# A change to a kernel

A Trainium2 kernel in raw Bass. Each change is traced through the code before it is run; then its result is given, and at the end why.

## The inputs

From the reference program:

~~~python
D_MODEL = 1024
BATCH = 1
SEQ = 512
DEPTH = 1
CHUNK = 64
HEAD_DIM = 64
D_A = 384
HEADS_A = D_A // HEAD_DIM
D_B = 256
HEADS_B = D_B // HEAD_DIM
D_C = 384
HEADS_C = D_C // HEAD_DIM
D_MIX = D_A + D_B + D_C
IN_COLS = 2 * D_A + 3 * D_B + 2 * D_C
CONV_A_WIDTH = 31
CONV_B_WIDTH = 3
SG_BLOCK = 128
PEER_HEADS = 8
D_KEY = 256
N_KEYS = 128
N_EXPERTS = N_KEYS * N_KEYS
TOPK = 16
PEER_BLOCK = 128
PLE_DIM = 256
EPS = 1e-6
D_MIX_2 = D_MODEL
SB_HEADS = 8
SB_HEAD_DIM = 64
SB_WIDTH = SB_HEADS * SB_HEAD_DIM
POOL_WINDOWS = (2, 4, 8, 16)
POOL_GROUPS = len(POOL_WINDOWS)
POOL_WIDTH = D_MIX_2 - SB_WIDTH
POOL_GROUP_DIM = POOL_WIDTH // POOL_GROUPS
IN_PROJ_COLS = 3 * SB_WIDTH + POOL_WIDTH
Q_BLOCK = 128
N_MEM = 256
MEM_HEADS = 4
MEM_HEAD_DIM = D_MODEL // MEM_HEADS
N_EXPERTS_2 = 32
TOP_K = 4
D_FF = D_MODEL
SWIGLU_LIMIT = 7.0
SWIGLU_ALPHA = 1.702
MOE_BLOCK = 128
RMS_EPS = 1e-5
_drawn_inputs = setup_inputs
def setup_inputs(seed=0):
    out = dict(first_inputs(seed))
    for name, value in second_inputs(seed + 1).items():
        if name != "x":
            out[name + "_2"] = value
    return out
def setup_inputs(seed=0):
    import zlib
    import numpy as np
    out = dict(_drawn_inputs(seed))
    spreads = {}
    factors = {'ln_c_b': 2.682,
     'g_mem_q_2': 2.695,
     'b_expert_in_2': 8.0,
     'b_expert_out_2': 8.0,
     'ln_a_b': 2.706,
     'g_ple': 2.695,
     'g_ffn': 3.083}
    for name, (base, spread) in spreads.items():
        noise = np.random.default_rng([zlib.crc32(name.encode()), seed]).standard_normal(out[name].shape)
        drawn = base * np.exp(spread * noise) if base else spread * noise
        out[name] = jnp.asarray(drawn.astype(out[name].dtype))
    for name, factor in factors.items():
        out[name] = (out[name] * factor).astype(out[name].dtype)
    return out
~~~

## The kernel

This version passes the check below. Parts that the changes do not touch are left out, as marked.

~~~python
from contextlib import ExitStack
from itertools import chain
import numpy as np
import concourse.bass as bass
from concourse import mybir
ALU = mybir.AluOpType
ACT = mybir.ActivationFunctionType
F32 = mybir.dt.float32
BF16 = mybir.dt.bfloat16
F16 = mybir.dt.float16
I32 = mybir.dt.int32
U32 = mybir.dt.uint32
AX = mybir.AxisListType.X
P = 128
S = 512
D = 1024
NT = S // P
# ... lines 18 to 20 left out
TA, TB, TC = D_A // P, D_B // P, D_C // P
# ... lines 22 to 25 left out
PH = 8
NK = 128
TOPK = 16
# ... lines 29 to 36 left out
NE = 32
EK = 4
FF = 1024
EPS1, EPS2 = 1e-6, 1e-5
# ... lines 41 to 47 stand in the diff
    return 64 + 32 * (p < 16) + 32 * (p < 3) + 32 * (p == NE - 1)
LONG = (3, 4, 5, 0, 6, 7, 8, 1, 9, 10, 11, 2, 12, 13, 14)
ORDER = [NE - 1] + [p for i, p in enumerate(LONG) for p in (p, 16 + i)]
ORDER.insert(NE - 2, 15)
# ... lines 52 to 92 left out
        self.at = {label: start + i + 1 for i, label in enumerate(self.labels)}
# ... lines 94 to 97 left out
def build(nc, t, out):
    ctx = ExitStack()
    with ctx:
        def sb(name, shape, dt=F32):
            return ctx.enter_context(nc.sbuf_tensor(name, shape, dt))
        def sem(name):
            return ctx.enter_context(nc.semaphore(name))
        arena = sb("arena", [P, 9 * CHUNK])
        wring = [arena[:, i * CHUNK:(i + 1) * CHUNK] for i in range(4)]
        tok = arena[:, 4 * CHUNK:5 * CHUNK].rearrange("p (t d) -> p t d", t=NT)
        X = arena[:, 5 * CHUNK:9 * CHUNK]
# ... lines 109 to 113 left out
        grow = sb("grow", [P, D])
        stat = sb("stat", [P, 128])
        bank = ctx.enter_context(nc.psum_tensor("banks", [P, 8, NC], F32))
        def const(name, lo=0, hi=None):
            o, w = _C[name]
            return cst[:, o + lo:o + (w if hi is None else hi)]
        def param(name, lo=0, hi=None):
            o, w = _Q[name]
            return par[:, o + lo:o + (w if hi is None else hi)]
        ident = const("ident")
# ... lines 124 to 129 stand in the diff
        pool_done = sem("pool_done")
        first_in = sem("first_in")
        param_in = sem("param_in")
        late_in = sem("late_in")
        rows_filled = sem("rows_filled")
        row_in = sem("row_in")
        chunk_in = [sem(f"chunk_in{i}") for i in range(4)]
        at = {"pe": 0, "dve": 0, "act": 0, "pool": 0, "late": 0, "row": 0}
        def steps(eng, labels):
            s = Steps(at[eng], labels)
            at[eng] = s.end()
            return s
# ... lines 142 to 149 left out
        nth = [place[0:i + 1].count(place[i]) for i in range(len(chunks))]
# ... lines 151 to 158 left out
        def over(x, n, p=P):
# ... lines 160 to 198 left out
            def add(self, eng, i, n):
                eng.wait_ge(pe_done, self.pe["p", i, n])
                hv = h[:, i, n * NC:(n + 1) * NC]
                nc.vector.tensor_tensor(hv, hv, bank[:, self.sums[i][n], :], ALU.add).then_inc(dve_done, 1)
# ... lines 203 to 214 left out
        def region(lo, n):
            return X[:, lo:lo + n]
# ... lines 217 to 236 left out
        VAL, GATE, BG, CG, XB, U = 0, TA, 2 * TA, 2 * TA + TB, 2 * TA + 2 * TB, 2 * TA + 3 * TB
# ... lines 238 to 240 left out
        ac = steps("act", [x for i in range(NT) for x in (("sq", i), ("sd", i))])
        pe = steps("pe", [("t", i, hf) for i in range(NT) for hf in range(2)])
        dvl = []
# ... lines 244 to 248 left out
        dv = steps("dve", dvl)
        with nc.Block() as block:
            @block.sync
            def _(sp):
                for i in range(NT):
                    sp.dma_start(h[:, i, :], t["x"][0][i * P:(i + 1) * P, :]).then_inc(x_in[i], 16)
                    if i == 0:
                        sp.dma_start(cst[:, :], t["consts"][:, :]).then_inc(first_in, 16)
                        sp.dma_start(par[:, :], t["params"][:, :]).then_inc(param_in, 16)
                load_chunk(sp, 0)
                load_chunk(sp, 1)
            @block.scalar
            def _(eng):
                for i in range(NT):
                    eng.wait_ge(x_in[i], 16)
                    nc.scalar.activation(tok[:, i, :], h[:, i, :], ACT.Square, accum_out=stat[:, i:i + 1]).then_inc(act_done, 1)
                    eng.wait_ge(act_done, ac["sq", i])
                    if i == 0:
                        eng.wait_ge(first_in, 16)
                    nc.scalar.activation(stat[:, 4 + i:5 + i], stat[:, i:i + 1], ACT.Sqrt, scale=1.0 / D,
                                         bias=const("eps", 0, 1)).then_inc(act_done, 1)
# ... lines 270 to 288 left out
            def _(eng):
                for i in range(NT):
                    eng.wait_ge(dve_done, dv["scale", i])
                    for hf in range(2):
                        for k in range(4):
                            kk = 4 * hf + k
                            mm = nc.tensor.transpose(bank[:, 2 * i + hf, k * P:(k + 1) * P], tok[:, i, kk * P:(kk + 1) * P], ident)
                        mm.then_inc(pe_done, 1)
# ... lines 297 to 303 left out
        VJ = 8 + NT - 1
        NJ = len(jobs)
# ... lines 306 to 311 left out
        dv = steps("dve", [("pad", c) for c in range(TA)] + [("glu", c) for c in range(TA)]
                   + [x for k in range(WA) for x in V_LN.get(k, []) + [("tap", k, c) for c in range(TA)]]
                   + [("am", 0), ("am", 1), ("ar", 0), ("as", 0), ("u1", 0), ("u2", 0)] + [("u1", 1, i) for i in range(TC)] + [("u2", 1)]
                   + [("ar", 1, 0), ("ar", 1, 1), ("as", 1, 0), ("ar", 1, 2), ("as", 1, 1), ("as", 1, 2)])
        ac = steps("act", [x for j in range(NJ) for x in [("z", j)] + (["vsq"] if j == VJ + 1 else [])
                           + (["vsd"] if j == VJ + 2 else [])] + [("asq", 0), ("asd", 0), ("asq", 1)]
                   + [("silu", 0, c) for c in range(TA)] + [("asd", 1, c) for c in range(TA)] + [("silu", 1, c) for c in range(TA)])
# ... lines 319 to 518 left out
        GK = PH * TOPK
        PAIR = 2
        HALF = P // 2
        BLOCK = P // 4
        HT = GK // 2
# ... lines 524 to 550 left out
        hot = region(o + 512, 2 * TOPK * TOPK)
# ... lines 552 to 599 left out
        for tt in range(NT):
# ... lines 601 to 670 left out
        for i, (pair, _, rest) in enumerate(Q_PAIRS):
# ... lines 672 to 733 left out
        row_at = at["row"]
        at["row"] += 32
        SCALE = (D // MH) ** -0.5
        W = 2 * P
        MU = KD * W
        TILES = [(0, 1), (2,), (3,)]
# ... lines 740 to 768 left out
        w_loaded = [sem(f"w_loaded{i}") for i in range(9)]
# ... lines 770 to 779 left out
        WS = [len(x) * P for x in TILES]
# ... lines 781 to 799 left out
        WIDTH = [[W, P], [P, P, P], [P, P, P, P]]
# ... lines 801 to 841 left out
        pel, acl, dvl, pol = [], [], [], []
# ... lines 843 to 1031 left out
        for tt in range(NT):
# ... lines 1033 to 1116 left out
        def mid_sp(sp):
# ... lines 1118 to 1130 left out
            for j, unit in enumerate(unit_order):
# ... lines 1132 to 1158 left out
                if unit == ("o2", LAST, 3):
                    fills = 0
                    any_rows = region(8192, 2 * D).rearrange("p (t d) -> p t d", t=2)
                    for i in range(OVER_AT, OVER_AT + NBO * 64, W):
                        sp.dma_start(y_dram[i:i + W, :].rearrange("(t p) d -> p t d", p=P), any_rows).then_inc(rows_filled, 16)
                        fills += 1
# ... lines 1165 to 1171 stand in the diff
                    sp.wait_ge(*when("pool", ("less", LAST, 3)))
                    router_loads(sp)
# ... lines 1174 to 1256 left out
        def early_pe(eng, s, mo=None):
# ... lines 1258 to 2230 left out
        R = region(o, NT * NE).rearrange("p (t e) -> p t e", t=NT)
        o += NT * NE
        rowhot_at = o
        rowhot = region(o, NT * EK * P // 2).bitcast(F16).rearrange("p (c r) -> p c r", c=NT * EK)
        o += NT * EK * P // 2
        poshot = region(o, NT * EK * NE // 2).bitcast(F16).rearrange("p (c b) -> p c b", c=NT * EK)
# ... lines 2237 to 2243 left out
        key, pos, cntf, cape, spare, nb2, bend2, bst2 = (region(o + i * NE, NE) for i in range(8))
        o += 8 * NE
        oge = region(o, NE * MAXO).rearrange("p (e j) -> p e j", e=NE)
        o += NE * MAXO
        NPAIR = NT * EK
        rsel, psel, caps, beyond, rowa, r2, r64, q2, b2sel, base1, base2, gap = (region(o + i * NPAIR, NPAIR) for i in range(12))
# ... lines 2250 to 2257 left out
        def small(lo, n, dt=F32, rows_=P):
            return extra[0:rows_, lo:lo + n] if dt == F32 else extra[0:rows_, lo:lo + n].bitcast(dt)
        gk = small(0, NPAIR)
        srow = small(16, NPAIR, I32)
        posf = small(32, NE)
        expert_at = small(64, NE, I32)
        slots = small(96, NE, I32)
# ... lines 2265 to 2272 stand in the diff
        xg = picked[:, 0:D]
        xT = work[:, 0:D].rearrange("p (k m) -> p k m", k=KD)
# ... lines 2275 to 2279 left out
        GB, UB, YB, HB, XB = (0, 2), (1, 3), (4, 3), (5, 0), 6
# ... lines 2281 to 2283 left out
        parts = [[(0, 64)] + ([(64, capacity(p) - 64)] if capacity(p) > 64 else []) for p in ORDER]
        pieces = [sum(nrows // 32 for x in parts[0:i] for _, nrows in x[1:]) for i in range(NE + 1)]
        seconds = [sum(len(x) - 1 for x in parts[0:i]) for i in range(NE + 1)]
        w_used = [sem(f"w_used{c}") for c in range(6)]
        rows_in = sem("rows_in")
        curs_ready = sem("curs_ready")
        pool_turn = sem("pool_turn")
        x_t = sem("x_t")
        x_e = sem("x_e")
        hot2_ready = sem("hot2_ready")
# ... lines 2294 to 2299 left out
        act_ok = [sem(f"act_ok{i}") for i in range(2)]
        h_t = [sem(f"h_t{i}") for i in range(2)]
        h_e = [sem(f"h_e{i}") for i in range(2)]
# ... lines 2303 to 2314 stand in the diff
            return 16 * ((6 * s + c) // 9 + 1)
        def after(eng, sem_, count):
            if not isinstance(count, int) or count > 0:
# ... lines 2318 to 2330 stand in the diff
            n = eng.value_load(live2[0:1, 0:1], min_val=0, max_val=NOVER)
            with eng.Fori(0, NBO // BATCH) as batch:
                with eng.If(batch * BATCH < n):
                    with eng.Fori(0, BATCH) as i:
# ... lines 2335 to 2340 left out
                    eng.nop()
            return n
# ... lines 2343 to 2349 stand in the diff
                        if s == 1:
                            sp.wait_ge(dve_done, dv["eati"])
                        e6 = sp.value_load(expert_at[0:1, p:p + 1], min_val=0, max_val=NE - 1) * 6
                    for c in ((0, 1, 3, 4, 2, 5) if s == 1 else range(6)):
# ... lines 2354 to 2360 left out
                        if i == 8:
                            sp.wait_ge(pe_done, pe["slots2"])
                            sp.wait_ge(dve_done, dv["gk"])
                        if i >= 9:
                            sp.wait_ge(w_used[(i - 9) % 6], (i - 9) // 6 + 1)
                        src = ew[c, :, :] if s == 0 else ew[bass.ds(e6 + c, 1), :, :].rearrange("o p n -> p (o n)")
                        sp.dma_start(slot(placed(s, c)), src).then_inc(w_loaded[placed(s, c)], 16)
# ... lines 2368 to 2397 stand in the diff
                    eng.sem_inc(pool_turn, 1)
# ... lines 2399 to 2405 stand in the diff
                for k in range(KD):
                    for tt in range(NT):
# ... lines 2408 to 2434 left out
                def transpose_rows(cap, i):
                    for k in range(4):
                        mm = nc.tensor.transpose(bank[:, XB + i, k * P:k * P + cap], xg[0:cap, (4 * i + k) * P:(4 * i + k + 1) * P],
                                                 ident[0:cap, 0:cap])
                    mm.then_inc(x_t, 1)
# ... lines 2440 to 2451 left out
                def out_of(i, nrows, c, w, ks=range(4)):
                    nj = 8 * nrows // P
                    hv = hT[i].rearrange("p (j m) -> p j m", j=4)
                    for k in ks:
                        kk = c % 2 * 4 + k
                        for tile, lo, width in tiles(nrows):
                            mm = nc.tensor.matmul(bank[tile, YB[i], 0:width], hv[:, kk % nj, kk // nj * nrows:(kk // nj + 1) * nrows],
                                                  w[:, k * D + lo:k * D + lo + width], start=kk == 0, stop=False, skip_group_check=True)
                    return mm
                def bias(b_, nrows, col, one_hot):
                    for tile, lo, width in tiles(nrows):
                        mm = nc.tensor.matmul(bank[tile, b_, 0:width], one_hot[:, 0:nrows], b3[:, col + lo:col + lo + width],
                                              start=False, stop=True, skip_group_check=True)
                    return mm
# ... lines 2466 to 2472 stand in the diff
                    last = len(parts[s]) - 1
                    eng.wait_ge(x_e, 2 * s + 2)
                    for c in range(4):
                        b_, col, done = ((GB, 0, gate_done), (UB, FF, up_done))[c // 2]
                        eng.wait_ge(w_loaded[placed(s, c)], loads(s, c))
# ... lines 2478 to 2489 left out
                        if s == 0 and c == 3:
                            eng.wait_ge(dve_done, dv["blkhot2"])
                            for c2 in range(NPAIR):
# ... lines 2493 to 2507 stand in the diff
                    after(eng, y_out[0], s)
                    eng.wait_ge(w_loaded[placed(s, 4)], loads(s, 4))
                    out_of(0, 64, 4, w[4], range(2))
                    eng.wait_ge(h_e[0], 2 * s + 2)
# ... lines 2512 to 2520 left out
                    if last == 0:
                        mm.then_inc(w_used[5], 1)
                    bias(YB[0], 64, 2 * FF, one_hot).then_inc(y_done[0], 1)
                    if last:
                        nrows = parts[s][1][1]
                        eng.wait_ge(h_e[1], pieces[s + 1])
# ... lines 2527 to 2557 stand in the diff
                nc.scalar.activation(tv[:, :, EK:2 * EK], tv[:, :, EK:2 * EK], ACT.Exp).then_inc(act_done, 1)
                def copy_rows(cap, count):
                    eng.wait_ge(x_t, count)
                    nc.scalar.activation(xT[:, 4:8, 0:cap], bank[:, XB + 1, :].rearrange("p (k m) -> p k m", k=4)[:, :, 0:cap],
                                         ACT.Copy).then_inc(x_e, 1)
                def sigmoid(i, nrows, nth):
                    width = D * nrows // P
                    eng.wait_ge(gate_ok[i], nth)
                    nc.scalar.activation(act_[i][:, 0:width], gsb_[i][:, 0:width], ACT.Sigmoid, scale=1.702).then_inc(sig_ok[i], 1)
# ... lines 2567 to 2605 stand in the diff
                    ins.then_inc(dve_done, 1)
                def copy_rows(cap, count):
                    eng.wait_ge(x_t, count)
                    nc.vector.tensor_copy(xT[:, 0:4, 0:cap], bank[:, XB, :].rearrange("p (k m) -> p k m", k=4)[:, :, 0:cap])\
                      .then_inc(x_e, 1)
# ... lines 2611 to 2618 left out
                V(nc.vector.tensor_copy(tok16, over(const("tok"), NE)))
# ... lines 2620 to 2675 left out
                def capacities(out, p_, n):
# ... lines 2677 to 2681 left out
                    eng.wait_ge(dve_done, dv["cap3", n])
                    V(nc.vector.tensor_scalar(out, out, 32.0, 64.0, ALU.mult, ALU.add))
                    eng.wait_ge(dve_done, dv["cap4", n])
                eng.wait_ge(dve_done, dv["psel"])
# ... lines 2686 to 2691 stand in the diff
                V(nc.vector.tensor_tensor(poshot, line(const("iota", 0, NE), NPAIR, NE), over(psel, NE), ALU.is_equal))
                eng.wait_ge(dve_done, dv["poseq"])
                ph4 = poshot.rearrange("p (t k) b -> p t (k b)", t=NT)
                V(nc.vector.tensor_tensor(ph4, ph4, over(const("tok"), EK * NE), ALU.mult))
# ... lines 2696 to 2703 left out
                eng.wait_ge(dve_done, dv["oge"])
                V(nc.vector.tensor_reduce(nb2, oge, AX, ALU.add))
                eng.wait_ge(dve_done, dv["nb2"])
                V(nc.vector.tensor_tensor_scan(out=bend2, data0=const("ones", 0, NE), data1=nb2, initial=0.0, op0=ALU.mult, op1=ALU.add))
# ... lines 2708 to 2713 stand in the diff
                V(nc.vector.tensor_reduce(b2sel, per_pair(oh2), AX, ALU.add))
                V(nc.vector.tensor_tensor(r2, rsel, caps, ALU.subtract))
                eng.wait_ge(dve_done, dv["r2"])
# ... lines 2717 to 2730 left out
                V(nc.vector.tensor_tensor(bh4, bh4, over(const("tok"), EK * NBO), ALU.mult))
# ... lines 2732 to 2755 left out
                def clip_gate(i, nrows, nth):
                    width = D * nrows // P
                    eng.wait_ge(gate_done[i], nth)
                    nc.vector.tensor_scalar(gsb_[i][:, 0:width], bank[:, GB[i], 0:width], 7.0, None, ALU.min).then_inc(gate_ok[i], 1)
                def gated(i, nrows, nth):
                    width = D * nrows // P
                    eng.wait_ge(sig_ok[i], nth)
                    nc.vector.tensor_tensor(act_[i][:, 0:width], act_[i][:, 0:width], gsb_[i][:, 0:width], ALU.mult).then_inc(mul_ok[i], 1)
                def activate(i, pieces, nth, before_, stored_before):
                    eng.wait_ge(up_done[i], nth)
                    eng.wait_ge(mul_ok[i], nth)
                    after(eng, y_st[i], stored_before)
                    for q in range(pieces):
                        u, a = piece(usb[i], q), piece(act_[i], q)
# ... lines 2770 to 2777 stand in the diff
                    for i, (_, nrows) in enumerate(parts[s]):
                        gated(i, nrows, nth[i])
                    if s == 0:
                        eng.wait_ge(pe_done, pe["slots2"])
                        V(nc.vector.tensor_scalar(slots2[:, 0:NBO], bank[0:64, HB[0], 0:NBO], float(S), None, ALU.add))
# ... lines 2783 to 2855 stand in the diff
    a = np.asarray(a)
    a = a.reshape(tiles, P, -1)
    return np.ascontiguousarray(a.transpose(1, 0, 2)).reshape(P, -1)
def kernel(**inputs):
# ... lines 2860 to 2864 left out
    parts = {
# ... lines 2866 to 2898 left out
~~~

## The check

Each version is built for the chip and then run in the instruction-level simulator with its race detector on. The run must end, and the outputs must be finite and agree with the reference within bounds. A version can fail by a data race, a semaphore race, a deadlock, NaN or inf, wrong values, a read of memory that it has not written, or a refusal by the build. The simulator fills memory that was never written with NaN and refuses most reads of bytes that still belong to an earlier tile. The race detector takes semaphore waits and drains, with what follows from them, as order. Queue order serves between TensorE's matmuls and transposes, except in the row-tile case below; on another engine it does not order a compute instruction's write after an earlier compute instruction's read, whatever the distance. It also counts as data races, when nothing orders them, two engines on one PSUM bank and 32-partition quadrant, reads included; two matmuls from different row tiles of one tiling mode into one bank and quadrant; and two Pool instructions in which different Q7 cores both read or both write the same 16 partitions, the cores being counted from each operand's start partition. A wait on an engine's compute instruction covers its earlier compute instructions. Most reads of SBUF or PSUM bytes last written under another tensor's name are refused, padding included.

## Change 1, to the kernel above

~~~diff
--- before.py
+++ after.py
@@ -41,7 +41,7 @@
 CHUNK = 4096
 NOVER = 29
 NBO = 32
-BATCH = 8
+BATCH = 32
 OVER_AT = NE * P
 MAXO = (S - 64) // 64
 def capacity(p):
@@ -124,6 +124,7 @@
         xn_dram = nc.dram_tensor("ffn_rows", (S, D), F32).ap()
         moe_dram = nc.dram_tensor("moe_rows", (S, D), F32).ap()
         y_dram = nc.dram_tensor("expert_rows", (OVER_AT + NBO * 64, D), F32).ap()
+        last_dram = nc.dram_tensor("last_expert_rows", (64, D), F32).ap()
         pe_done = sem("pe_done")
         dve_done = sem("dve_done")
         act_done = sem("act_done")
@@ -1165,7 +1166,8 @@
                     by_position = y_dram[0:OVER_AT, :].rearrange("(q r) d -> r q d", r=P)
                     for cap, positions in ((64, range(16, NE - 1)), (96, list(range(3, 16)) + [NE - 1])):
                         for q in positions:
-                            sp.dma_start(by_position[cap:P, q, :], any_rows[0:P - cap, q % 2, :]).then_inc(rows_filled, 16)
+                            filled_from = 0 if q == ORDER[-1] else cap
+                            sp.dma_start(by_position[filled_from:P, q, :], any_rows[0:P - filled_from, q % 2, :]).then_inc(rows_filled, 16)
                             fills += 1
                 if unit == ("mq", LAST, 3):
                     sp.wait_ge(*when("pe", ("ssum", LAST)))
@@ -2265,8 +2267,14 @@
         blk2f = small(128, NBO + 1)
         blk2 = small(161, NBO + 1, I32)
         slots2 = small(194, NBO + 1, I32, 64)
+        lastm, rowf, lpart, glast, gk_rest = (small(1920 + i * NPAIR, NPAIR) for i in range(5))
+        erow = small(1920 + 5 * NPAIR, NPAIR, I32)
+        lsum, gl = (small(1920 + 6 * NPAIR + i * NT, NT) for i in range(2))
+        lrow = small(1920 + 6 * NPAIR + 2 * NT, NT, I32)
+        any2 = small(1920 + 6 * NPAIR + 3 * NT, 1)
         hot = sb("hot", [3 * NE, NE], BF16)
         live2 = sb("live2", [P, 1], I32)
+        before_last = sb("before_last", [P, 1], I32)
         hot2 = sb("hot2", [3 * NE, 64], BF16)
         curs = sb("curs", [64, 1], I32)
         work = aT[:, :, :].rearrange("p k s -> p (k s)")
@@ -2303,12 +2311,22 @@
         y_done = [sem(f"y_done{i}") for i in range(2)]
         y_out = [sem(f"y_out{i}") for i in range(2)]
         y_st = [sem(f"y_st{i}") for i in range(2)]
-        all_stored = sem("all_stored")
-        all_loaded = sem("all_loaded")
         pe_turn = sem("pe_turn")
         def slot(i):
             return arena[:, i * CHUNK:(i + 1) * CHUNK]
         SLOTS = (0, 1, 2, 3, 4, 6, 7, 8, 5)
+        FINAL = NE - 1
+        LAST_AT = ORDER[FINAL]
+        NOWHERE = 2 * OVER_AT
+        Y_ROWS = OVER_AT + NBO * 64
+        assert capacity(LAST_AT) == 64
+        got = [slot(i)[:, j * D:(j + 1) * D] for i in (3, 6, 4) for j in range(4)]
+        late = [slot(7)[:, j * D:(j + 1) * D] for j in range(NT)]
+        result = [slot(8)[:, j * D:(j + 1) * D] for j in range(NT)]
+        NGOT = len(got)
+        got_in = [sem(f"got_in{j}") for j in range(NGOT)]
+        late_rows_in = [sem(f"late_rows_in{j}") for j in range(NT)]
+        out_stored = sem("out_stored")
         def placed(s, c):
             return SLOTS[(6 * s + c) % 9]
         def loads(s, c):
@@ -2318,13 +2336,20 @@
                 eng.wait_ge(sem_, count)
         dvl = ["ones16", "lt16", "tok16", "lgT", "lg"] + [("mx", i) for i in range(NT)] + [("ix", i) for i in range(NT)] + ["tf", "tsub"]
         dvl += [("oh", i) for i in range(NT)] + ["Mf", "M", "R", "first1", "first2", "firsthot", "key", "cntf", "above", "pos", "slots0", "eqp", "eqe", "eat", "eati", "hot"]
-        dvl += ["selr", "rsel", "selp", "psel", ("cap1", 0), ("cap2", 0), ("cap3", 0), ("cap4", 0), "beyond", "rowa", "rowhot", "poseq", "poshot"]
+        dvl += ["selr", "rsel", "selp", "psel", ("cap1", 0), ("cap2", 0), ("cap3", 0), ("cap4", 0), "beyond", "lastm", "rowa", "rowhot", "poseq", "poshot"]
         dvl += ["slots"]
-        dvl += [("cap1", 1), ("cap2", 1), ("cap3", 1), ("cap4", 1), "spare", "spare64", "oge", "nb2", "bend2", "bst2", "live2", "selb", "b2sel", "r2",
+        dvl += [("cap1", 1), ("cap2", 1), ("cap3", 1), ("cap4", 1), "spare", "spare64", "oge", "nb2", "bend2", "bst2", "live2", "any2", "turned2", "turn2", "selb", "b2sel", "r2",
                 "r64", "qge", "q2", "row2", "blk2s", "rowhot2", "blkeq", "blkhot2", "base1", "base2", "gap", "gap2", "frow", "srow",
-                "cmpb", "blk2f", "blk2m", "blk2", "esum", "erec", "gk", "slots2"]
+                "cmpb", "blk2f", "blk2m", "blk2", "esum", "erec", "gk", "slots2", "rowf", "erow", "lpart", "lsum", "lrow", "glast", "gk_rest", "gl"]
         dv = steps("dve", dvl)
         ac = steps("act", ["exp"])
+        EARLY_ADDS = 2
+        end_dv = steps("dve", [("add", tt, k) for tt in range(NT) for k in range(EK)]
+                       + [x for tt in range(NT) for x in [("last", tt)] + ([("rstd", tt - 1), ("scale", tt - 1)] if tt else [])]
+                       + [("rstd", NT - 1), ("scale", NT - 1)])
+        end_ac = steps("act", [x for tt in range(NT) for x in (("sq", tt), ("sd", tt))])
+        at["row"] += 16
+        row_at = at["row"]
         pe = steps("pe", ["lgT", "lg", "cnt", "rank", "slots0", "slots", "slots2"])
         ew = t["expert_w"]
         def each_extra(eng, body):
@@ -2343,7 +2368,7 @@
         with nc.Block() as block:
             @block.sync
             def _(sp):
-                for s, p in enumerate(ORDER):
+                for s, p in enumerate(ORDER[0:FINAL]):
                     if s == 0:
                         e6 = 0
                     else:
@@ -2368,30 +2393,41 @@
                 def body(b):
                     e6 = sp.value_load(blk2[0:1, bass.ds(b, 1)], min_val=0, max_val=NE - 1) * 6
                     for c in range(6):
-                        sp.wait_ge(w_used[c], b + NE)
-                        sp.dma_start(slot(placed(NE, c)), ew[bass.ds(e6 + c, 1), :, :].rearrange("o p n -> p (o n)"))\
-                          .then_inc(w_loaded[placed(NE, c)], 16)
-                n = each_extra(sp, body)
-                for i in range(3):
-                    sp.wait_ge(w_loaded[i], 16 * 22)
+                        sp.wait_ge(w_used[c], b + FINAL)
+                        sp.dma_start(slot(placed(FINAL, c)), ew[bass.ds(e6 + c, 1), :, :].rearrange("o p n -> p (o n)"))\
+                          .then_inc(w_loaded[placed(FINAL, c)], 16)
+                each_extra(sp, body)
+                used_before = sp.value_load(before_last[0:1, 0:1], min_val=1, max_val=FINAL + NOVER)
+                e6 = sp.value_load(expert_at[0:1, LAST_AT:LAST_AT + 1], min_val=0, max_val=NE - 1) * 6
                 for c in range(6):
-                    sp.wait_ge(w_loaded[placed(NE, c)], n * 16 + loads(NE, c) - 16)
-                    sp.sem_inc(all_loaded, 1)
+                    i = 6 * FINAL + c
+                    sp.wait_ge(w_used[(i - 9) % 6], (i - 9) // 6 + 1)
+                    sp.wait_ge(w_used[c], used_before)
+                    sp.dma_start(slot(placed(FINAL, c)), ew[bass.ds(e6 + c, 1), :, :].rearrange("o p n -> p (o n)"))\
+                      .then_inc(w_loaded[placed(FINAL, c)], 16)
+                sp.dma_start(grow[:, :], t["g_final_2"].rearrange("(o d) -> o d", o=1).to_broadcast([P, D]))\
+                  .then_inc(row_in, 16)
+                for tt in range(NT):
+                    sp.wait_ge(dve_done, end_dv["scale", tt])
+                    sp.dma_start(out[0, tt * P:(tt + 1) * P, :], result[tt]).then_inc(out_stored, 16)
+                sp.wait_ge(out_stored, 16 * NT)
             @block.gpsimd
             def _(eng):
                 eng.wait_ge(dve_done, dv["slots0"])
-                for s, p in enumerate(ORDER):
+                def rows_of(p):
+                    cap = capacity(p)
+                    eng.indirect_dma_start(xg[0:cap, :], None, moe_dram, bass.IndirectOffsetOnAxis(ap=slots[0:cap, p:p + 1], axis=0),
+                                           bounds_check=S - 1, oob_is_err=False)\
+                       .then_inc(rows_in, 16)
+                for s, p in enumerate(ORDER[0:FINAL]):
                     if s == 1:
                         eng.wait_ge(dve_done, dv["slots"])
                     if s:
                         eng.wait_ge(x_t, 2 * s)
-                    cap = capacity(p)
-                    eng.indirect_dma_start(xg[0:cap, :], None, moe_dram, bass.IndirectOffsetOnAxis(ap=slots[0:cap, p:p + 1], axis=0),
-                                           bounds_check=S - 1, oob_is_err=False)\
-                       .then_inc(rows_in, 16)
+                    rows_of(p)
                 eng.wait_ge(dve_done, dv["slots2"])
                 def body(b):
-                    eng.wait_ge(x_t, b * 2 + 2 * NE)
+                    eng.wait_ge(x_t, b * 2 + 2 * FINAL)
                     eng.sem_inc(pool_turn, 1)
                     eng.tensor_copy(curs[:, :], slots2[:, bass.ds(b, 1)]).then_inc(curs_ready, 1)
                     eng.wait_ge(curs_ready, b + 1)
@@ -2399,7 +2435,28 @@
                     eng.indirect_dma_start(xg[0:64, :], None, moe_dram, bass.IndirectOffsetOnAxis(ap=curs[:, :], axis=0),
                                            bounds_check=S - 1, oob_is_err=False)\
                        .then_inc(rows_in, 16)
-                each_extra(eng, body)
+                n = each_extra(eng, body)
+                eng.wait_ge(x_t, n * 2 + 2 * FINAL)
+                eng.sem_inc(pool_turn, 1)
+                rows_of(LAST_AT)
+                def rows_back(dst, src, nrows, index, sem_):
+                    eng.indirect_dma_start(dst, None, src, bass.IndirectOffsetOnAxis(ap=index, axis=0),
+                                           bounds_check=nrows - 1, oob_is_err=False)\
+                       .then_inc(sem_, 16)
+                eng.wait_ge(dve_done, dv["gl"])
+                for c in range(3, 6):
+                    eng.wait_ge(w_used[c], FINAL)
+                eng.wait_ge(y_st[1], sum(16 * P // x[1][1] for x in parts if len(x) > 1))
+                eng.wait_ge(y_st[0], n * 32 + 32 * FINAL)
+                eng.sem_inc(pool_turn, 1)
+                for i in range(NPAIR):
+                    if i >= NGOT:
+                        eng.wait_ge(dve_done, end_dv["add", (i - NGOT) // EK, (i - NGOT) % EK])
+                    rows_back(got[i % NGOT], y_dram, Y_ROWS, erow[:, i:i + 1], got_in[i % NGOT])
+                eng.wait_ge(y_st[0], n * 32 + (32 * FINAL + 32))
+                eng.sem_inc(pool_turn, 1)
+                for tt in range(NT):
+                    rows_back(late[tt], last_dram, 64, lrow[:, tt:tt + 1], late_rows_in[tt])
             @block.tensor
             def _(eng):
                 eng.wait_ge(late_in, r_at)
@@ -2466,7 +2523,7 @@
                 eng.wait_ge(rows_in, 16)
                 for i in range(2):
                     transpose_rows(capacity(ORDER[0]), i)
-                for s, p in enumerate(ORDER):
+                for s, p in enumerate(ORDER[0:FINAL]):
                     w = [slot(placed(s, c)) for c in range(6)]
                     one_hot = hot[:, p:p + 1].to_broadcast([3 * NE, 64])
                     nth = [s + 1, seconds[s] + 1]
@@ -2493,15 +2550,13 @@
                                 mm = nc.tensor.matmul(bank[0:64, 5, 0:NBO], rowhot2[:, c2, :], blkhot2[:, c2, :],
                                                       start=c2 == 0, stop=c2 == NPAIR - 1)
                             mm.then_inc(pe_done, 1)
-                    if s + 1 < NE:
-                        eng.wait_ge(rows_in, 16 * (s + 2))
-                        transpose_rows(capacity(ORDER[s + 1]), 0)
+                    eng.wait_ge(rows_in, 16 * (s + 2))
+                    transpose_rows(capacity(ORDER[s + 1]), 0)
                     if s == 0:
                         eng.wait_ge(dve_done, dv["slots2"])
                     eng.wait_ge(act_ok[0], 2 * s + 1)
                     transpose_act(0, 0)
-                    if s + 1 < NE:
-                        transpose_rows(capacity(ORDER[s + 1]), 1)
+                    transpose_rows(capacity(ORDER[s + 1]), 1)
                     eng.wait_ge(act_ok[0], 2 * s + 2)
                     transpose_act(0, 1)
                     eng.wait_ge(h_e[0], 2 * s + 1)
@@ -2527,31 +2582,40 @@
                         for c in range(4, 6):
                             out_of(1, nrows, c, w[c]).then_inc(w_used[c], 1)
                         bias(YB[1], nrows, 2 * FF, one_hot).then_inc(y_done[1], 1)
-                wx = [slot(placed(NE, c)) for c in range(6)]
-                def body(b):
-                    eng.wait_ge(rows_in, b * 16 + 16 * (NE + 1))
-                    eng.sem_inc(pe_turn, 1)
-                    for i in range(2):
-                        transpose_rows(64, i)
-                    eng.wait_ge(x_e, b * 2 + 2 * (NE + 1))
+                wx = [slot(placed(FINAL, c)) for c in range(6)]
+                def block_of_64(before, one_hot, ready, more):
+                    eng.wait_ge(x_e, before * 2 + (2 * FINAL + 2))
                     for c in range(4):
                         b_, col, done = ((GB, 0, gate_done), (UB, FF, up_done))[c // 2]
-                        eng.wait_ge(w_loaded[placed(NE, c)], b * 16 + loads(NE, c))
+                        eng.wait_ge(w_loaded[placed(FINAL, c)], before * 16 + loads(FINAL, c))
                         into(b_[0], 0, 64, c, wx[c]).then_inc(w_used[c], 1)
                         if c % 2:
-                            eng.wait_ge(hot2_ready, b + 1)
-                            bias(b_[0], 64, col, hot2).then_inc(done[0], 1)
-                    eng.wait_ge(act_ok[0], b * 2 + (2 * NE + 1))
+                            if ready is not None:
+                                eng.wait_ge(hot2_ready, ready)
+                            bias(b_[0], 64, col, one_hot).then_inc(done[0], 1)
+                    if more:
+                        eng.wait_ge(rows_in, before * 16 + 16 * (FINAL + 2))
+                        eng.sem_inc(pe_turn, 1)
+                        transpose_rows(64, 0)
+                    eng.wait_ge(act_ok[0], before * 2 + (2 * FINAL + 1))
                     transpose_act(0, 0)
-                    eng.wait_ge(act_ok[0], b * 2 + (2 * NE + 2))
+                    if more:
+                        transpose_rows(64, 1)
+                    eng.wait_ge(act_ok[0], before * 2 + (2 * FINAL + 2))
                     transpose_act(0, 1)
-                    eng.wait_ge(h_e[0], b * 2 + (2 * NE + 2))
-                    eng.wait_ge(y_out[0], b + NE)
-                    for c in range(4, 6):
-                        eng.wait_ge(w_loaded[placed(NE, c)], b * 16 + loads(NE, c))
-                        out_of(0, 64, c, wx[c]).then_inc(w_used[c], 1)
-                    bias(YB[0], 64, 2 * FF, hot2).then_inc(y_done[0], 1)
-                each_extra(eng, body)
+                    eng.wait_ge(h_e[0], before * 2 + (2 * FINAL + 1))
+                    eng.wait_ge(y_out[0], before + FINAL)
+                    eng.wait_ge(w_loaded[placed(FINAL, 4)], before * 16 + loads(FINAL, 4))
+                    out_of(0, 64, 4, wx[4], range(2))
+                    eng.wait_ge(h_e[0], before * 2 + (2 * FINAL + 2))
+                    out_of(0, 64, 4, wx[4], range(2, 4)).then_inc(w_used[4], 1)
+                    eng.wait_ge(w_loaded[placed(FINAL, 5)], before * 16 + loads(FINAL, 5))
+                    out_of(0, 64, 5, wx[5]).then_inc(w_used[5], 1)
+                    bias(YB[0], 64, 2 * FF, one_hot).then_inc(y_done[0], 1)
+                def body(b):
+                    block_of_64(b, hot2, b + 1, True)
+                n = each_extra(eng, body)
+                block_of_64(n, hot[:, LAST_AT:LAST_AT + 1].to_broadcast([3 * NE, 64]), None, False)
             @block.scalar
             def _(eng):
                 eng.wait_ge(dve_done, dv["tsub"])
@@ -2567,39 +2631,46 @@
                 def copy_act(i, q, nth):
                     eng.wait_ge(h_t[i], nth)
                     nc.scalar.activation(piece(hT[i], q), piece(bank[:, HB[q], :], q), ACT.Copy).then_inc(h_e[i], 1)
-                def store(i, nrows, nth, row):
+                def store(i, nrows, nth, row, into=y_dram):
                     width = D * nrows // P
                     eng.wait_ge(y_done[i], nth)
                     nc.scalar.activation(ysb[i][:, 0:width], bank[:, YB[i], 0:width], ACT.Copy).then_inc(y_out[i], 1)
                     eng.wait_ge(y_out[i], nth)
                     for n in range(P // nrows):
-                        dst = y_dram[row:row + nrows, n * width:(n + 1) * width] if isinstance(row, int) else \
-                            y_dram[bass.ds(row, nrows), n * width:(n + 1) * width]
+                        dst = into[row:row + nrows, n * width:(n + 1) * width] if isinstance(row, int) else \
+                            into[bass.ds(row, nrows), n * width:(n + 1) * width]
                         eng.dma_start(dst, ysb[i][n * nrows:(n + 1) * nrows, 0:width]).then_inc(y_st[i], 16)
                 copy_rows(capacity(ORDER[0]), 2)
-                for s, p in enumerate(ORDER):
+                for s, p in enumerate(ORDER[0:FINAL]):
                     nth = [s + 1, seconds[s] + 1]
                     for i, (_, nrows) in enumerate(parts[s]):
                         sigmoid(i, nrows, nth[i])
                     for q in range(2):
                         copy_act(0, q, 2 * s + q + 1)
-                    if s + 1 < NE:
-                        copy_rows(capacity(ORDER[s + 1]), 2 * (s + 2))
+                    copy_rows(capacity(ORDER[s + 1]), 2 * (s + 2))
                     if len(parts[s]) > 1:
                         for q in range(parts[s][1][1] // 32):
                             copy_act(1, q, pieces[s] + q + 1)
                     for i, (r0, nrows) in enumerate(parts[s]):
                         store(i, nrows, nth[i], p * P + r0)
+                def block_of_64(before, row, into, more):
+                    sigmoid(0, 64, before + (FINAL + 1))
+                    for q in range(2):
+                        copy_act(0, q, before * 2 + (2 * FINAL + q + 1))
+                    if more:
+                        copy_rows(64, before * 2 + 2 * (FINAL + 2))
+                    store(0, 64, before + (FINAL + 1), row, into)
                 def body(b):
-                    copy_rows(64, b * 2 + 2 * (NE + 1))
-                    sigmoid(0, 64, b + (NE + 1))
-                    for q in range(2):
-                        copy_act(0, q, b * 2 + (2 * NE + q + 1))
-                    store(0, 64, b + (NE + 1), b * 64 + OVER_AT)
+                    block_of_64(b, b * 64 + OVER_AT, y_dram, True)
                 n = each_extra(eng, body)
-                eng.wait_ge(y_st[1], sum(16 * P // x[1][1] for x in parts if len(x) > 1))
-                eng.wait_ge(y_st[0], n * 32 + 32 * NE)
-                eng.sem_inc(all_stored, 1)
+                block_of_64(n, 0, last_dram, False)
+                for tt in range(NT):
+                    eng.wait_ge(dve_done, end_dv["last", tt])
+                    nc.scalar.activation(result[tt], h[:, tt, :], ACT.Square, accum_out=stat[:, tt:tt + 1])\
+                      .then_inc(act_done, 1)
+                    eng.wait_ge(act_done, end_ac["sq", tt])
+                    nc.scalar.activation(stat[:, 4 + tt:5 + tt], stat[:, tt:tt + 1], ACT.Sqrt, scale=1.0 / D,
+                                         bias=const("eps", 1, 2)).then_inc(act_done, 1)
             @block.vector
             def _(eng):
                 def V(ins):
@@ -2686,6 +2757,7 @@
                 capacities(caps, psel, 0)
                 V(nc.vector.tensor_tensor(beyond, rsel, caps, ALU.is_ge))
                 eng.wait_ge(dve_done, dv["beyond"])
+                V(nc.vector.scalar_tensor_tensor(out=lastm, in0=psel, scalar=float(LAST_AT), in1=beyond, op0=ALU.is_equal, op1=ALU.is_gt))
                 V(nc.vector.scalar_tensor_tensor(out=rowa, in0=beyond, scalar=float(S), in1=rsel, op0=ALU.mult, op1=ALU.add))
                 eng.wait_ge(dve_done, dv["rowa"])
                 V(nc.vector.tensor_tensor(rowhot, line(const("iota"), NPAIR, P), over(rowa, P), ALU.is_equal))
@@ -2708,6 +2780,11 @@
                 eng.wait_ge(dve_done, dv["bend2"])
                 V(nc.vector.tensor_tensor(bst2, bend2, nb2, ALU.subtract))
                 V(nc.vector.tensor_copy(live2[:, :], bend2[:, NE - 1:NE]))
+                V(nc.vector.tensor_scalar(any2, bend2[:, NE - 1:NE], 0.5, FINAL - 1.0, ALU.is_gt, ALU.mult))
+                eng.wait_ge(dve_done, dv["any2"])
+                V(nc.vector.tensor_tensor(any2, any2, bend2[:, NE - 1:NE], ALU.add))
+                eng.wait_ge(dve_done, dv["turned2"])
+                V(nc.vector.tensor_scalar(before_last[:, :], any2, 1.0, None, ALU.add))
                 eng.wait_ge(dve_done, dv["bst2"])
                 V(nc.vector.tensor_tensor(oh2, oh, chosen(bst2.rearrange("p (t o e) -> p t o e", t=1, o=1)), ALU.mult))
                 eng.wait_ge(dve_done, dv["selb"])
@@ -2770,8 +2847,21 @@
                         nc.vector.tensor_scalar(u, piece(bank[:, UB[i], :], q), 7.0, -7.0, ALU.min, ALU.max).then_inc(up_ok[i], 1)
                         eng.wait_ge(up_ok[i], before_ + (q + 1))
                         nc.vector.scalar_tensor_tensor(out=a, in0=u, scalar=1.0, in1=a, op0=ALU.add, op1=ALU.mult).then_inc(act_ok[i], 1)
+                def last_picks():
+                    V(nc.vector.tensor_copy(rowf, srow[:, :]))
+                    eng.wait_ge(dve_done, dv["rowf"])
+                    V(nc.vector.scalar_tensor_tensor(out=erow, in0=lastm, scalar=float(NOWHERE), in1=rowf, op0=ALU.mult, op1=ALU.add))
+                    V(nc.vector.scalar_tensor_tensor(out=lpart, in0=rowf, scalar=-float(LAST_AT * P + NOWHERE), in1=lastm, op0=ALU.add, op1=ALU.mult))
+                    eng.wait_ge(dve_done, dv["lpart"])
+                    V(nc.vector.tensor_reduce(lsum, lpart.rearrange("p (t k) -> p t k", t=NT), AX, ALU.add))
+                    eng.wait_ge(dve_done, dv["lsum"])
+                    V(nc.vector.tensor_scalar(lrow, lsum, float(NOWHERE), None, ALU.add))
+                    V(nc.vector.tensor_tensor(glast, gk[:, :], lastm, ALU.mult))
+                    eng.wait_ge(dve_done, dv["glast"])
+                    V(nc.vector.tensor_tensor(gk_rest, gk[:, :], glast, ALU.subtract))
+                    V(nc.vector.tensor_reduce(gl, glast.rearrange("p (t k) -> p t k", t=NT), AX, ALU.add))
                 stored = [0, 0]
-                for s, p in enumerate(ORDER):
+                for s, p in enumerate(ORDER[0:FINAL]):
                     nth = [s + 1, seconds[s] + 1]
                     for i, (_, nrows) in enumerate(parts[s]):
                         clip_gate(i, nrows, nth[i])
@@ -2783,73 +2873,50 @@
                     for i, (_, nrows) in enumerate(parts[s]):
                         activate(i, nrows // 32, nth[i], 2 * s if i == 0 else pieces[s], stored[i])
                         stored[i] += 16 * P // nrows
-                    if s + 1 < NE:
-                        copy_rows(capacity(ORDER[s + 1]), 2 * s + 3)
+                    copy_rows(capacity(ORDER[s + 1]), 2 * s + 3)
+                    if s == 1:
+                        last_picks()
                 def body(b):
-                    copy_rows(64, b * 2 + (2 * NE + 1))
-                    eng.wait_ge(y_done[0], b + NE)
+                    eng.wait_ge(y_done[0], b + FINAL)
                     nc.vector.tensor_scalar(hot2[:, :], cst[0:3 * NE, _C["emod"][0]:_C["emod"][0] + 64],
                                             blk2f[0:3 * NE, bass.ds(b, 1)], None, ALU.is_equal).then_inc(hot2_ready, 1)
-                    clip_gate(0, 64, b + (NE + 1))
-                    gated(0, 64, b + (NE + 1))
-                    activate(0, 2, b + (NE + 1), b * 2 + 2 * NE, b * 32 + 32 * NE)
-                each_extra(eng, body)
-        got = [region(j * D, D) for j in range(8)]
-        got_in = [sem(f"got_in{j}") for j in range(8)]
-        stored = sem("stored")
-        dv = steps("dve", [x for tt in range(NT) for x in [("add", tt, k) for k in range(EK)]
-                           + ([("rstd", tt - 1), ("scale", tt - 1)] if tt else [])] + [("rstd", NT - 1), ("scale", NT - 1)])
-        ac = steps("act", [x for tt in range(NT) for x in (("sq", tt), ("sd", tt))])
-        at["row"] += 16
-        row_at = at["row"]
-        with nc.Block() as block:
-            @block.gpsimd
-            def _(eng):
-                for n in range(NT * EK):
-                    tt, k = n // EK, n % EK
-                    if n >= 8:
-                        eng.wait_ge(dve_done, dv["add", tt - 8 // EK, k])
-                    eng.indirect_dma_start(got[n % 8], None, y_dram,
-                                           bass.IndirectOffsetOnAxis(ap=srow[:, n:n + 1], axis=0))\
-                       .then_inc(got_in[n % 8], 16)
-            @block.vector
-            def _(eng):
+                    clip_gate(0, 64, b + (FINAL + 1))
+                    gated(0, 64, b + (FINAL + 1))
+                    activate(0, 2, b + (FINAL + 1), b * 2 + 2 * FINAL, b * 32 + 32 * FINAL)
+                    copy_rows(64, b * 2 + (2 * FINAL + 3))
+                n = each_extra(eng, body)
+                def add(i):
+                    tt, k = i // EK, i % EK
+                    eng.wait_ge(got_in[i % NGOT], 16 * (i // NGOT + 1))
+                    if k:
+                        eng.wait_ge(dve_done, end_dv["add", tt, k - 1])
+                    nc.vector.scalar_tensor_tensor(out=h[:, tt, :], in0=got[i % NGOT], scalar=gk_rest[:, i:i + 1],
+                                                   in1=h[:, tt, :], op0=ALU.mult, op1=ALU.add).then_inc(dve_done, 1)
+                def add_last(tt):
+                    eng.wait_ge(late_rows_in[tt], 16)
+                    eng.wait_ge(dve_done, end_dv["add", tt, EK - 1])
+                    nc.vector.scalar_tensor_tensor(out=h[:, tt, :], in0=late[tt], scalar=gl[:, tt:tt + 1],
+                                                   in1=h[:, tt, :], op0=ALU.mult, op1=ALU.add).then_inc(dve_done, 1)
                 def scale(tt):
                     rstd = stat[:, 8 + tt:9 + tt]
-                    eng.wait_ge(act_done, ac["sd", tt])
+                    eng.wait_ge(act_done, end_ac["sd", tt])
                     nc.vector.reciprocal(rstd, stat[:, 4 + tt:5 + tt]).then_inc(dve_done, 1)
-                    eng.wait_ge(dve_done, dv["rstd", tt])
-                    nc.vector.scalar_tensor_tensor(out=tok[:, tt, :], in0=h[:, tt, :], scalar=rstd, in1=grow[:, :],
+                    eng.wait_ge(dve_done, end_dv["rstd", tt])
+                    nc.vector.scalar_tensor_tensor(out=result[tt], in0=h[:, tt, :], scalar=rstd, in1=grow[:, :],
                                                    op0=ALU.mult, op1=ALU.mult).then_inc(dve_done, 1)
+                clip_gate(0, 64, n + (FINAL + 1))
+                gated(0, 64, n + (FINAL + 1))
+                for i in range(EARLY_ADDS):
+                    add(i)
+                activate(0, 2, n + (FINAL + 1), n * 2 + 2 * FINAL, n * 32 + 32 * FINAL)
+                for i in range(EARLY_ADDS, NPAIR):
+                    add(i)
                 eng.wait_ge(row_in, row_at)
                 for tt in range(NT):
-                    for k in range(EK):
-                        n = tt * EK + k
-                        eng.wait_ge(got_in[n % 8], 16 * (n // 8 + 1))
-                        if k:
-                            eng.wait_ge(dve_done, dv["add", tt, k - 1])
-                        nc.vector.scalar_tensor_tensor(out=h[:, tt, :], in0=got[n % 8], scalar=gk[:, n:n + 1],
-                                                       in1=h[:, tt, :], op0=ALU.mult, op1=ALU.add).then_inc(dve_done, 1)
+                    add_last(tt)
                     if tt:
                         scale(tt - 1)
                 scale(NT - 1)
-            @block.scalar
-            def _(eng):
-                for tt in range(NT):
-                    eng.wait_ge(dve_done, dv["add", tt, EK - 1])
-                    nc.scalar.activation(tok[:, tt, :], h[:, tt, :], ACT.Square, accum_out=stat[:, tt:tt + 1])\
-                      .then_inc(act_done, 1)
-                    eng.wait_ge(act_done, ac["sq", tt])
-                    nc.scalar.activation(stat[:, 4 + tt:5 + tt], stat[:, tt:tt + 1], ACT.Sqrt, scale=1.0 / D,
-                                         bias=const("eps", 1, 2)).then_inc(act_done, 1)
-            @block.sync
-            def _(sp):
-                sp.dma_start(grow[:, :], t["g_final_2"].rearrange("(o d) -> o d", o=1).to_broadcast([P, D]))\
-                  .then_inc(row_in, 16)
-                for tt in range(NT):
-                    sp.wait_ge(dve_done, dv["scale", tt])
-                    sp.dma_start(out[0, tt * P:(tt + 1) * P, :], tok[:, tt, :]).then_inc(stored, 16)
-                sp.wait_ge(stored, 16 * NT)
 _RAW = ["x", "w_in", "ln_c_g", "ln_c_b", "w_out", "g_ffn", "w_q", "g_final", "mem_2", "w_pool_2", "g_ffn_2", "w_router_2",
         "b_router_2", "g_final_2"]
 def _channels(a, tiles):
~~~

### Trace

1. Hunks in order.
- BATCH 8 to 32: `each_extra` trip counts.
- New DRAM `last_dram` [64, D].
- The `y_dram` fill covers all 128 rows of position `ORDER[-1]`.
- New `small` slices at 1920 and up, and `before_last`.
- `all_stored`, `all_loaded` go; `got` (slots 3, 6, 4), `late` (7), `result` (8) and their semaphores come.
- `dvl` labels, `end_dv`, `end_ac`, `row_at`.
- SP: 31 experts, extras, final weights, `grow`, output.
- Pool: 31 row gathers, extras, final gather, 16 `y_dram` gathers, 4 `last_dram` gathers.
- PE and ACT: main loop to FINAL, `block_of_64` for extras and last expert, then the norm on ACT.
- DVE: `lastm`, `any2`, `last_picks`, adds, scale. The separate last Block goes.

2. Constants. ORDER begins [31, 3, 16, ...], 31 entries; `insert(30, 15)` puts 15 before the last, 30. LAST_AT = 30, capacity 64, so the assert holds. ORDER[30] = 15, capacity 96. FINAL = 31. NBO//BATCH = 1, so one outer trip and 32 inner ones. The inner guard lines are left out; n is at most 29, below 32.

3. Label order. DVE issues `beyond`, `lastm`, `rowa`, as listed. After `live2` come the compare (`any2`), the add (`turned2`) and `before_last` (`turn2`), then `selb`. At s = 1 `last_picks` issues rowf, erow, lpart, lsum, lrow, glast, gk_rest, gl: the listed order, after `slots2`. The end issues 16 adds, then last 0, last 1, rstd 0, scale 0, and so on, as in `end_dv`. Each dependent read has its wait; the wait on `rowf` also covers the older `gk` and `lastm`.

4. Weight slots. Index 186 + c: 186 % 9 = 6, so c = 0..5 take slots 7, 8, 5, 0, 1, 2. loads(31, 0) = 16·21 = 336, and chunks 6, 15, ..., 177 are 20 earlier loads: agrees. loads(31, 3) = 352 after 21 loads: agrees. Extra b adds 16, and the final block waits n·16 more.

5. Can the final load overwrite weights in use? With n = 0 `before_last` is 1, and `w_used[(i - 9) % 6]` does the work: c = 0 gives w_used[3] >= 30, chunk 177 (s = 29, c = 3). With n > 0, 30 + n + 1 = 31 + n: all n extras have used chunk c. In the extras, `w_used[c] >= b + FINAL` at b = 0, c = 0 means s = 30 used its chunk 0, later on PE than chunk 177. SP waited for `dv["gk"]` at i == 8, after `turn2`, so its `before_last` load is ordered. Safe.

6. Row pipeline. Pool makes 31 gathers; the next waits x_t >= 62. PE at s = 30 waits rows_in 16·32 and transposes 64 rows, which come from extra 0 or, when n = 0, from the final gather; both have 64 rows. Extra b waits rows_in 16(33 + b). For n = 1 Pool issues the final gather after x_t >= 64, which s = 30 reaches. x_e is 2 + 2·31 = 64 after s = 30, and `block_of_64` waits 64 + 2·before. ACT waits x_t 66 + 2b, DVE 65 + 2b. The last block transposes nothing more. Counts close for n = 0, 1 and 29.

7. PSUM in `block_of_64`. Banks 0 and 1 take gate and up. Bank 0 is reused by `transpose_act(0, 1)` after act_ok, which follows the clip of bank 0. The next block writes bank 0 after `h_e[0]` reached its second count, so ACT's copy is over. Bank 5 at s = 30 was also used by the 32-row part, and PE waited `h_e[1], pieces[s + 1]`. Bank 4 waits `y_out[0] >= before + 31`. Banks 6 and 7 are rewritten after x_e, waited on at the block's head. xT is rewritten after x_t, behind the gate and up matmuls in PE order. `hot2` is rewritten after y_done[0] >= b + 31, the previous bias.

8. Do the early gathers hit live slots? Slots 3, 4, 6 hold chunks 183, 184, 185 (s = 30, c = 3, 4, 5). Pool waits `w_used[c] >= FINAL` for c = 3..5, the very uses of those chunks. The extras and final weights go elsewhere, so nothing loads there again. got[i % 12] is reused at i = 12 only after add 0; got_in then needs 32.

9. Could `y_st[0] >= 32n + 992` be met by the final store's increments before older data lands? The DMA page of the Trainium skill warns that two transfers in flight on one semaphore can fill each other's count. Here DVE's final `activate` first waits for that same count, and the final store follows act_ok through PE and y_done. The earlier stores have therefore landed. The final 32 come from the two DMAs that Pool waits for together.

10. Cycle? DVE adds 0 and 1 before the final `activate`. They need Pool gathers 0 and 1, which need `gl`, w_used at 31 and stores of 31 + n blocks: none depends on the final activate. Gathers 12..15 need adds 0..3; adds 2 and 3 follow the activate. The late gathers wait for the final store and stand behind gathers 12..15 on Pool. No cycle.

11. Index values. `lastm` = (psel == 30) > beyond, 1 only for a held row of position 30. erow adds 8192 there, above the bound 6143, so the transfer is skipped; others lie in `y_dram`. lpart = rowf − 12032 for such a pair; lrow = lsum + 8192 = rowf − 3840, in 0..63, or 8192 when the token has none. All are integers exact in fp32. A token picks an expert once, so a sum over four has one term.

12. Do skipped rows bring NaN or never-written bytes? `got` then shows old weights or an earlier gather; all of `arena` is one tensor, written by weight DMAs. A chunk is 4·D fp32 columns, so finite, and gk_rest is gk − gk = 0 there. `late` shows slot 7, the last chunk 0, times gl = 0. Finite, adds zero. `last_dram` is written whole: 64 rows, two halves of 512 columns.

13. The tail. Slots 7 and 8 are overwritten only after the final y_st, or after `last`, behind it; all PE reads are past. ACT's Square writes result[tt], DVE's scale writes it after `sd`, SP stores after `scale`. `grow` is loaded under row_in and waited for. Its earlier printed users lie outside this block.

14. The fill with filled_from = 0 reads any_rows[0:128], the same rows the full-height fills read; the number of fills is unchanged. New operands are fp32 or I32 SBUF tiles on all partitions from 0; pointer scalars [P, 1] start in the same quadrant. The width of `extra`, and whether 1920 to 2028 is free in it, stand in lines left out. Semaphores grow by 6 net; the total is not printed.

15. Weighing. Every traced count, slot and value closes. The riskiest new access is the set of gathers into slots 3, 6, 4 and from `y_dram` while the last expert runs; `eng.wait_ge(w_used[c], FINAL)` and `eng.wait_ge(y_st[0], n * 32 + 32 * FINAL)` close it. What remains open is the unseen layout of `extra`. The forecast is that the version passes.

Verdict before the run: it passes the check (chance of passing: 82 in 100).

### Result

The version passed the check.

## Why change 1 passed

A near version failed with a data race:

~~~text
RaceCondition: Single-core race (core 0)
WRITE(expert_rows) without proper synchronization with prior op READ(expert_rows) that updates got_in2 to 16, but this WRITE only waited on got_in2 >= 0. Both are SDMA packets (numbered per (queue, engine) ring, over the whole run, in the order their producers registered them): prior is packet #546 on SWDGE queue 0 (qPoolDynamic) engine 0; current is packets on HWDGE queue of Activation (qActDynamicHW) engines 0,1,2,3,4,5,6,7,8,9,10,11,12,13,14,15 (#130 on engine 0): different DMA queues, and nothing but a waited semaphore orders packets across queues. Remedy: wait the earlier DMA's semaphore  [cut]
[cut]
~~~

From that version to this one (the hunks that bear on the fault; 2 others are left out):

~~~diff
--- before.py
+++ after.py
@@ -125,4 +125,5 @@
         moe_dram = nc.dram_tensor("moe_rows", (S, D), F32).ap()
         y_dram = nc.dram_tensor("expert_rows", (OVER_AT + NBO * 64, D), F32).ap()
+        last_dram = nc.dram_tensor("last_expert_rows", (64, D), F32).ap()
         pe_done = sem("pe_done")
         dve_done = sem("dve_done")
@@ -2439,7 +2440,7 @@
                 eng.sem_inc(pool_turn, 1)
                 rows_of(LAST_AT)
-                def rows_back(dst, index, sem_):
-                    eng.indirect_dma_start(dst, None, y_dram, bass.IndirectOffsetOnAxis(ap=index, axis=0),
-                                           bounds_check=Y_ROWS - 1, oob_is_err=False)\
+                def rows_back(dst, src, nrows, index, sem_):
+                    eng.indirect_dma_start(dst, None, src, bass.IndirectOffsetOnAxis(ap=index, axis=0),
+                                           bounds_check=nrows - 1, oob_is_err=False)\
                        .then_inc(sem_, 16)
                 eng.wait_ge(dve_done, dv["gl"])
@@ -2452,9 +2453,9 @@
                     if i >= NGOT:
                         eng.wait_ge(dve_done, end_dv["add", (i - NGOT) // EK, (i - NGOT) % EK])
-                    rows_back(got[i % NGOT], erow[:, i:i + 1], got_in[i % NGOT])
+                    rows_back(got[i % NGOT], y_dram, Y_ROWS, erow[:, i:i + 1], got_in[i % NGOT])
                 eng.wait_ge(y_st[0], n * 32 + (32 * FINAL + 32))
                 eng.sem_inc(pool_turn, 1)
                 for tt in range(NT):
-                    rows_back(late[tt], lrow[:, tt:tt + 1], late_rows_in[tt])
+                    rows_back(late[tt], last_dram, 64, lrow[:, tt:tt + 1], late_rows_in[tt])
             @block.tensor
             def _(eng):
@@ -2631,5 +2632,5 @@
                     eng.wait_ge(h_t[i], nth)
                     nc.scalar.activation(piece(hT[i], q), piece(bank[:, HB[q], :], q), ACT.Copy).then_inc(h_e[i], 1)
-                def store(i, nrows, nth, row):
+                def store(i, nrows, nth, row, into=y_dram):
                     width = D * nrows // P
                     eng.wait_ge(y_done[i], nth)
@@ -2637,6 +2638,6 @@
                     eng.wait_ge(y_out[i], nth)
                     for n in range(P // nrows):
-                        dst = y_dram[row:row + nrows, n * width:(n + 1) * width] if isinstance(row, int) else \
-                            y_dram[bass.ds(row, nrows), n * width:(n + 1) * width]
+                        dst = into[row:row + nrows, n * width:(n + 1) * width] if isinstance(row, int) else \
+                            into[bass.ds(row, nrows), n * width:(n + 1) * width]
                         eng.dma_start(dst, ysb[i][n * nrows:(n + 1) * nrows, 0:width]).then_inc(y_st[i], 16)
                 copy_rows(capacity(ORDER[0]), 2)
@@ -2653,5 +2654,5 @@
                     for i, (r0, nrows) in enumerate(parts[s]):
                         store(i, nrows, nth[i], p * P + r0)
-                def block_of_64(before, row, more):
+                def block_of_64(before, row, into, more):
                     sigmoid(0, 64, before + (FINAL + 1))
                     for q in range(2):
@@ -2659,9 +2660,9 @@
                     if more:
                         copy_rows(64, before * 2 + 2 * (FINAL + 2))
-                    store(0, 64, before + (FINAL + 1), row)
+                    store(0, 64, before + (FINAL + 1), row, into)
                 def body(b):
-                    block_of_64(b, b * 64 + OVER_AT, True)
+                    block_of_64(b, b * 64 + OVER_AT, y_dram, True)
                 n = each_extra(eng, body)
-                block_of_64(n, LAST_AT * P, False)
+                block_of_64(n, 0, last_dram, False)
                 for tt in range(NT):
                     eng.wait_ge(dve_done, end_dv["last", tt])
@@ -2851,5 +2852,5 @@
                     eng.wait_ge(dve_done, dv["rowf"])
                     V(nc.vector.scalar_tensor_tensor(out=erow, in0=lastm, scalar=float(NOWHERE), in1=rowf, op0=ALU.mult, op1=ALU.add))
-                    V(nc.vector.scalar_tensor_tensor(out=lpart, in0=rowf, scalar=-float(NOWHERE), in1=lastm, op0=ALU.add, op1=ALU.mult))
+                    V(nc.vector.scalar_tensor_tensor(out=lpart, in0=rowf, scalar=-float(LAST_AT * P + NOWHERE), in1=lastm, op0=ALU.add, op1=ALU.mult))
                     eng.wait_ge(dve_done, dv["lpart"])
                     V(nc.vector.tensor_reduce(lsum, lpart.rearrange("p (t k) -> p t k", t=NT), AX, ALU.add))
~~~

The riskiest place is the overlap of the final expert's store with the early gathers. Pool issues them after `eng.wait_ge(y_st[0], n * 32 + 32 * FINAL)`, which covers the earlier stores of part 0. The final store comes later, and while it is issued most gathers may still be in flight. One thing that keeps this right is `block_of_64(n, 0, last_dram, False)`: that store writes another DRAM tensor, read only by `rows_back(late[tt], last_dram, 64, ...)` behind `n * 32 + (32 * FINAL + 32)`.

The near version had `block_of_64(n, LAST_AT * P, False)` into `y_dram`. Its message gives a READ(expert_rows) that raises `got_in2`, on the Pool queue, against a WRITE(expert_rows) on Activation's queue. It names no instructions; the pair is likely gather 2 and that store. The number fits: `EARLY_ADDS = 2` puts adds 0 and 1, with their waits on `got_in0` and `got_in1`, before DVE's final `activate`, on which the store depends; `got_in2` has no such path.

The deciding rule is the message's: only a waited semaphore orders packets across queues.

The trace in hindsight. The forecast was right. 

Step 15 comes nearest to deciding it by naming the early gathers, but the wait it quotes on `y_st[0]` covers stores before the final one. Step 12 treats `last_dram` only for finite values, and step 13 orders the tail without naming it; none says that the separate tensor parts the final store from the gathers still in flight. Step 10 sees adds 0 and 1 before the final `activate` but tests only for a cycle.

Step 14 left the layout of `extra` from 1920 and the semaphore total to lines not printed; step 2 left the inner guard to them. The pass settles these for this check.

To carry over. When gathers with indices known only at run time are moved ahead of a later store, check whether that store writes the same DRAM tensor and whether a waited semaphore covers every gather.
